# A change to a kernel

A Trainium2 kernel in raw Bass. Each change is traced through the code before it is run; then its result is given, and at the end why.

## The inputs

From the reference program:

~~~python
D_MODEL = 1024
BATCH = 1
SEQ = 256
DEPTH = 2
HEAD_DIM = 64
N_HEADS = 4
BRANCH_WIDTH = N_HEADS * HEAD_DIM
N_BRANCHES = 4
Q_BLOCK = 128
RMS_EPS = 1e-6
DSW_PATTERNS = ((128, 1), (512, 4), (2048, 16))
MLA_Q_RANK = 192
MLA_KV_RANK = 128
MLA_NOPE_DIM = 64
MLA_ROPE_DIM = 32
MLA_V_DIM = 64
ROPE_THETA = 10000.0
NSA_CMP_BLOCK = 32
NSA_CMP_STRIDE = 16
NSA_CMP_HIDDEN = 128
NSA_SEL_BLOCK = 64
NSA_TOP_N = 16
NSA_WINDOW = 512
NSA_KV_DIM = 64
NSA_FORCE_SCORE = 1e9
N_ALIBI_HEADS = 8
D_IN = sum(w for _, w in IN_SPLITS)
N_MIXERS = 2
N_ATTN_LAYERS = (DEPTH + 1) // 2
N_RWKV_LAYERS = DEPTH // 2
DA_HEADS = 8
DA_HEAD_DIM = D_MODEL // (2 * DA_HEADS)
DA_QBLOCK = 128
RMS_EPS_2 = 1e-5
RW_HEAD = 64
RW_HEADS = D_MODEL // RW_HEAD
RW_DECAY_LORA = max(32, int(round(1.8 * D_MODEL ** 0.5 / 32)) * 32)
RW_AAA_LORA = max(32, int(round(1.8 * D_MODEL ** 0.5 / 32)) * 32)
RW_MV_LORA = max(32, int(round(1.3 * D_MODEL ** 0.5 / 32)) * 32)
RW_GN_EPS = 64e-5
MOE_GROUPS = 4
def setup_inputs(seed=0):
    out = dict(first_inputs(seed))
    for name, value in second_inputs(seed + 1).items():
        if name != "x":
            out[name + "_2"] = value
    return out
def setup_inputs(seed=0):
    import zlib
    import numpy as np
    out = dict(_drawn_inputs(seed))
    spreads = {}
    factors = {'mla_q_norm': 7.563,
     'mla_kv_norm': 4.418,
     'nsa_b1': 8.0,
     'nsa_b2': 6.786,
     'b_merge': 8.0,
     'attn_subln_g_2': 6.259,
     'rw_w1_2': 8.0,
     'rw_w2_2': 8.0,
     'rw_a0_2': 5.66,
     'rw_k_k_2': 8.0,
     'rw_k_a_2': 7.034,
     'rw_lnx_g_2': 22.492,
     'rw_lnx_b_2': 24.318,
     'moe_rg_b_2': 8.0,
     'moe_re_b_2': 8.0}
    for name, (base, spread) in spreads.items():
        noise = np.random.default_rng([zlib.crc32(name.encode()), seed]).standard_normal(out[name].shape)
        drawn = base * np.exp(spread * noise) if base else spread * noise
        out[name] = __import__('jax').numpy.asarray(drawn.astype(out[name].dtype))
    for name, factor in factors.items():
        out[name] = (out[name] * factor).astype(out[name].dtype)
    return out
~~~

## The kernel

This version passes the check below. Parts that the changes do not touch are left out, as marked.

~~~python
import math
from contextlib import ExitStack
import numpy as np
import concourse.bass as bass
from concourse import mybir
F = mybir.dt.float32
ALU = mybir.AluOpType
ACT = mybir.ActivationFunctionType
AX = mybir.AxisListType.X
ADD, SUB, MUL, MAX, MIN = ALU.add, ALU.subtract, ALU.mult, ALU.max, ALU.min
P = 128
S = 256
D = 1024
NT = 2
KT = 8
L1 = 2
RING = 4
MORE = 2
CAP = 64
SLOT = 4096
NEG = -1e30
E = 32
ALPHA = 4.0 ** 0.25
HORD = (0, 2, 1, 3)
def tables():
    s = 2.0 ** -(np.arange(8) + 1.0)
    sl_a, sl_c = s[0::2], s[1::2]
    t = np.arange(S)
    dist = t[:, None] - t[None, :]
    cnt = np.zeros((S, S))
    for win, dil in ((128, 1), (512, 4), (2048, 16)):
        cnt += (dist >= 0) & (dist % dil == 0) & (dist <= win)
    lc = np.where(cnt > 0, np.log(np.maximum(cnt, 1)), NEG)
    causal = np.where(dist >= 0, 0.0, NEG)
    out = {}
    def per_tile(name, full):
        for tt in range(NT):
            w = P * (tt + 1)
            out[f"{name}{tt}"] = full[:, tt * P:(tt + 1) * P, :w].transpose(1, 0, 2).reshape(P, 4 * w)
    per_tile("ba", np.stack([np.where(cnt > 0, lc - sl_a[h] * dist, NEG) for h in HORD]))
    per_tile("bc", np.stack([np.where(dist >= 0, -sl_c[h] * dist, NEG) for h in HORD]))
    per_tile("cz", np.stack([causal] * 4))
    dc = t[:, None] - (np.arange(15) * 16 + 31)[None, :]
# ... lines 44 to 47 left out
    for tt in range(NT):
# ... lines 49 to 54 left out
    for name, f in (("cos", np.cos), ("sin", np.sin)):
        v = f(ang).transpose(1, 0, 2)
        v = np.repeat(v[:, :, None, :], 4, axis=2).reshape(P, 8, 16)
        out[name] = np.concatenate([v, v], axis=1).reshape(P, 256)
    out["idn"] = np.eye(P)
    i = np.arange(P)
    out["upp"] = (i[:, None] > i[None, :]).astype(float)
# ... lines 62 to 75 left out
    out["iog"] = np.tile(np.arange(4.0), (P, 1))
    out["ios"] = np.tile(np.arange(64.0), (P, 1))
    out["ioe"] = np.tile(np.arange(32.0), (P, 1))
    out["rst"] = np.tile((np.arange(S) % 64 != 0).astype(float), (P, 1))
    return {k: np.ascontiguousarray(v, np.float32) for k, v in out.items()}
FIRST_TABLES = ("ba0", "ba1", "bc0", "bc1", "cm0", "cm1", "st0", "cos", "sin", "upp")
class Queue:
    def __init__(self, name, sem, chained):
        self.name, self.sem, self.chained = name, sem, chained
        self.items, self.n, self.first = [], 0, []
    def add(self, fn, waits=(), inc=1, chain=None):
        waits = list(waits) + self.first
        self.first = []
        if (self.chained if chain is None else chain) and self.n:
            waits.append((self.sem, self.n))
        self.items.append((fn, waits, self.sem if inc else None, 1))
        self.n += 1 if inc else 0
        return (self.sem, self.n)
    def dma(self, out, in_, sem, waits=()):
        self.items.append((lambda e: e.dma_start(out, in_), list(waits) + self.first, sem, 16))
        self.first = []
    def last(self):
        return (self.sem, self.n)
    def ago(self, k):
        return (self.sem, self.n - k)
    def wait_for(self, eng, waits, seen):
        for w in waits:
            w = w() if callable(w) else w
            if w is None:
                continue
            s, v = w
            if v > seen.get(id(s), 0) and not (s is self.sem and not self.chained):
                eng.wait_ge(s, v)
                seen[id(s)] = v
    def split(self, flag, waits):
        self.outer, self.n0 = self.items, self.n
        self.items = []
        self.fl = (flag, list(waits) + self.first)
        self.first = []
    def other(self):
        self.yes, self.n1 = self.items, self.n
        self.items, self.n = [], self.n0
    def join(self):
        assert self.n == self.n1, (self.name, self.n - self.n0, self.n1 - self.n0)
        self.outer.append((self.fl[0], self.fl[1], (self.yes, self.items), None))
        self.items = self.outer
    def emit(self, eng, items=None, seen=None):
        seen = {} if seen is None else seen
        for fn, waits, sem, by in self.items if items is None else items:
            self.wait_for(eng, waits, seen)
            if by is None:
# ... lines 127 to 135 left out
            if sem is not None:
                ins.then_inc(sem, by)
class Chunk:
    def __init__(self, ap, tok):
        self.ap, self.tok, self.free = ap, tok, None
def program(nc, T, out, stop=None, dump=None):
    tabs = tables()
    with ExitStack() as ctx:
        def sb(name, w, parts=P):
            return ctx.enter_context(nc.sbuf_tensor(name, [parts, w], F))[:, :]
        def sem(name):
            return ctx.enter_context(nc.semaphore(name))
        V = Queue("vector", sem("sv"), True)
        A = Queue("scalar", sem("sa"), True)
        G = Queue("gpsimd", sem("sg"), True)
        M = Queue("tensor", sem("sm"), False)
        W = Queue("sync", sem("sw"), False)
        queues = (V, A, G, M, W)
        psum = [ctx.enter_context(nc.psum_tensor(f"ps{i}", [P, 1024], F))[:, :] for i in range(4)]
        pfree = [[] for _ in range(4)]
        pnext = [0]
        def ps():
            i = pnext[0] % 4
            pnext[0] += 1
            return i, psum[i]
        def tt(q, o, a, b, op, *w, **k):
            return q.add(lambda e: e.tensor_tensor(o, a, b, op), w, **k)
        def ts(q, o, a, s1, s2, op0, op1, *w, **k):
            if op1 is None:
                return q.add(lambda e: e.tensor_scalar(o, a, s1, None, op0), w, **k)
            return q.add(lambda e: e.tensor_scalar(o, a, s1, s2, op0, op1), w, **k)
        def stt(o, a, s, b, op0, op1, *w, **k):
            return V.add(lambda e: e.scalar_tensor_tensor(out=o, in0=a, scalar=s, in1=b, op0=op0, op1=op1), w, **k)
        def red(o, a, op, *w, **k):
            return V.add(lambda e: e.tensor_reduce(o, a, AX, op), w, **k)
        def rec(o, a, *w, **k):
            return V.add(lambda e: e.reciprocal(o, a), w, **k)
        def cp(q, o, a, *w, **k):
            if q is A:
                return q.add(lambda e: e.activation(o, a, ACT.Copy), w, **k)
            return q.add(lambda e: e.tensor_copy(o, a), w, **k)
        def act(o, a, f, *w, bias=None, scale=1.0, acc=None, **k):
            kw = {"scale": scale}
            if bias is not None:
                kw["bias"] = bias
            if acc is not None:
                kw["accum_out"] = acc
            return A.add(lambda e: e.activation(o, a, f, **kw), w, **k)
        def ms(q, o, v, *w):
            return q.add(lambda e: e.memset(o, v), w)
        def mm(lst, *w):
            tok = None
            for n, (o, l, r, s0, s1) in enumerate(lst):
                end = n == len(lst) - 1
                tok = M.add(lambda e, o=o, l=l, r=r, s0=s0, s1=s1:
                            e.matmul(o, l, r, start=s0, stop=s1, skip_group_check=True),
                            w if n == 0 else (), inc=1 if end else 0)
            return tok
        def tr(lst, *w):
            tok = None
            for n, (o, i, idt) in enumerate(lst):
                end = n == len(lst) - 1
                tok = M.add(lambda e, o=o, i=i, idt=idt: e.transpose(o, i, idt), w if n == 0 else (),
                            inc=1 if end else 0)
            return tok
        def barrier():
            toks = [q.last() for q in queues if q.n and q is not W]
            for q in (V, A, G, M):
                q.first += [t for t in toks if t[0] is not q.sem]
        def bc(ap, shape):
            return ap.to_broadcast(shape)
        ring = [sb(f"ring{i}", SLOT) for i in range(RING)]
        rsem = [sem(f"sr{i}") for i in range(RING + MORE)]
        rcount = [0] * (RING + MORE)
        rwait = [None] * (RING + MORE)
        order = list(range(RING))
        def lend(aps, waits):
            for m, ap in enumerate(aps):
                ring.append(ap)
                rwait[RING + m] = list(waits)
                order.insert(0, RING + m)
        def give_back():
            del ring[RING:]
            order[:] = [k for k in order if k < RING]
        def load(*parts):
            k = order.pop(0)
            order.append(k)
            old = rwait[k]
            for j, (dst, src) in enumerate(parts):
                waits = []
                if j == 0 and old is not None:
                    waits = old if isinstance(old, list) else [lambda: old.free]
                W.dma(dst(ring[k]), src, rsem[k], waits)
                rcount[k] += 16
            rwait[k] = c = Chunk(ring[k], (rsem[k], rcount[k]))
            return c
        def cols(w, kt=KT):
            return lambda s: s[:, 0:kt * w].rearrange("p (k n) -> p k n", k=kt)
        def wsrc(ap, c0, w):
            return ap.rearrange("(k p) n -> p k n", p=P)[:, :, c0:c0 + w]
        def load_cols(ap, c0, w):
            c = load((cols(w, ap.shape[0] // P), wsrc(ap, c0, w)))
            c.v = c.ap[:, 0:ap.shape[0] // P * w].rearrange("p (k n) -> p k n", n=w)
            return c
# ... lines 240 to 245 left out
        apos = [0]
        def carve(w):
            a = arena[:, apos[0]:apos[0] + w]
            apos[0] += w
            assert apos[0] <= 21900, apos[0]
            return a
        s_c, s_f = sem("s_c"), sem("s_f")
        nload = {id(s_c): 0, id(s_f): 0}
        def start_load(dst, src, s=s_f):
            A.dma(dst, src, s)
            nload[id(s)] += 16
        tab = {}
# ... lines 258 to 273 left out
        def rows_in(i):
            w = [lnfree[0]] if lnfree[0] else []
            G.dma(lnr[0], T["lrows"][i], s_ln[0], w)
            nln[0] += 16
            return lnr[0], (s_ln[0], nln[0])
# ... lines 279 to 307 left out
        idn = tab["idn"]
        VO, RO = vec_layout(), row_layout()
        def vcol(name, k=0, parts=slice(0, P)):
            o = VO[name] + k
            return vec[parts, o:o + 1]
        def rrow(name, w, off=0):
            o = RO[name] + off
            return row[:, o:o + w]
        sm_pos = [0]
        def sml(w):
            if sm_pos[0] + w > 256:
                sm_pos[0] = 0
            o = sm_pos[0]
            sm_pos[0] += w
            return small[:, o:o + w]
        def rms_scale(ss, n, eps, *w):
            t = ts(V, ss, ss, 1.0 / n, eps, MUL, ADD, *w)
            t = act(ss, ss, ACT.Sqrt, t)
            return rec(ss, ss, t)
# ... lines 327 to 346 left out
        def proj_T(lhs, rhs, nk, outs, *w):
            lst = []
            for o, c in outs:
                for k in range(nk):
                    lst.append((o, lhs[:, k, c], rhs[:, k, :], k == 0, k == nk - 1))
            return mm(lst, *w)
        def proj_tok(lhs, rhs, nk, o, c, *w):
            lst = []
            for t in range(NT):
                for k in range(nk):
                    lst.append((o[t], lhs[:, k, t * P:(t + 1) * P], rhs[:, k, c], k == 0, k == nk - 1))
            return mm(lst, *w)
        def silu(dst, src, tmp, *w):
            act(tmp, src, ACT.Sigmoid, *w)
            return tt(V, dst, src, tmp, MUL, A.last())
        def two(p, w):
            return p.rearrange("p (a n) -> p a n", a=2)[:, :, 0:w]
        Sb, Pb, PTb = ([carve(512), carve(1024)] for _ in range(3))
        base_first = apos[0]
        def scores4(t, score, SL, scale, bias, guard, *w):
            i, p = ps()
            tok = mm(score(p), *w, *pfree[i])
            s_ = Sb[t][:, 0:4 * SL]
            e = stt(s_.rearrange("p (a n) -> p a n", a=2), two(p, 2 * SL), scale,
                    bias.rearrange("p (a n) -> p a n", a=2), MUL, ADD, tok, A.last())
            pfree[i] = [e]
            mx = sml(4)
            red(mx, s_.rearrange("p (u n) -> p u n", u=4), MAX)
            ts(V, mx, mx, -1.0, 1e29 if guard else None, MUL, MIN if guard else None)
            return mx
        def exps4(t, mx, SL, guard):
            sm = sml(4)
            p4 = Pb[t][:, 0:4 * SL].rearrange("p (u n) -> p u n", u=4)
            e = V.last()
            for u in range(4):
                act(p4[:, u, :], Sb[t][:, u * SL:(u + 1) * SL], ACT.Exp, e, M.last(), bias=mx[:, u:u + 1],
                    acc=sm[:, u:u + 1])
            return p4, sm, A.last()
        def sums4(sm, tok, guard):
            if guard:
                ts(V, sm, sm, 1e-30, None, MAX, None, tok)
            return rec(sm, sm, tok)
# ... lines 389 to 417 left out
        def dmp(name, ap):
            if dump is not None and name in dump:
                s_ = sem(f"s_d{name}")
                W.dma(dump[name], ap, s_, [q.last() for q in (V, A, G, M) if q.n])
                dumps.append((s_, 16))
                for q in (V, A, G, M):
                    q.first.append((s_, 16))
        dumps = []
        def first_layer(l):
# ... lines 427 to 442 left out
            win = T["w_in"][l]
            def tok_major(c, w, c0=0):
                i, p = ps()
                o = p.rearrange("p (t n) -> p t n", t=NT)
                tok = proj_tok(hT, c.v, KT, [o[:, t, 0:w] for t in range(NT)], slice(c0, c0 + w),
                               c.tok, *hTok, *pfree[i])
                return i, two(p, w), tok
            def gate_of(i, src, tok, g):
                e = silu(g, src, tmp[:, 0:512].rearrange("p (t n) -> p t n", t=NT), tok, V.last())
                pfree[i] = [e]
            def heads_T(c, c0, dsts):
                i, p = ps()
                tok = proj_T(c.v, hT, KT, [(p[:, n * 256:(n + 1) * 256], slice(c0 + n * P, c0 + (n + 1) * P))
                                           for n in range(2 * len(dsts))], c.tok, *hTok, *pfree[i])
                for n, d in enumerate(dsts):
                    e = cp(A, d, p[:, n * 512:(n + 1) * 512].rearrange("p (j s) -> p j s", j=2), tok, M.last())
                pfree[i] = [e]
                return e
            def score_qk(q, k, t):
                SL = P * (t + 1)
                def go(p):
                    return [(p[:, hh * 512 + j * SL:hh * 512 + (j + 1) * SL],
                             q[64 * hh:64 * hh + 64, j, t * P:(t + 1) * P],
                             k(hh, j)[:, 0:SL], True, True) for j in range(2) for hh in range(2)]
                return go
            def merge_gate(b, half, dst):
                c = load_cols(T["w_merge"][l, b], 512 * half, 512)
                def step(m):
                    i, p = ps()
                    tok = proj_T(c.v, hT, KT, [(p[:, n * 256:(n + 1) * 256], slice((2 * m + n) * P, (2 * m + n + 1) * P))
                                               for n in range(2)], c.tok, *pfree[i])
                    if m:
                        c.free = M.last()
                    for n in range(2):
                        k = 2 * m + n
                        act(dst[:, k * 256:(k + 1) * 256], p[:, n * 256:(n + 1) * 256], ACT.Sigmoid, tok,
                            bias=vcol("bm", 32 * l + 8 * b + 4 * half + k))
                    pfree[i] = [A.last()]
                return step
            gates_left = [(b, half) for b in range(3) for half in range(2)]
            def fill():
                b, half = gates_left.pop(0)
                step = merge_gate(b, half, sgates[b][:, 1024 * half:1024 * half + 1024])
                step(0)
                step(1)
            def finish_branch(b, gated=False):
                if not gated:
                    tt(V, y, y, gate, MUL)
                i, p = ps()
                tok = tr([(p[:, k * 256 + t * P:k * 256 + t * P + P], y[:, t, k * P:(k + 1) * P], idn)
                          for k in range(2) for t in range(NT)], V.last(), *pfree[i])
                pfree[i] = [cp(A, yT[b], p[:, 0:512].rearrange("p (k s) -> p k s", k=2), tok)]
            def y4(t):
                return y[:, t, :].rearrange("p (h n) -> p h n", h=4)
# ... lines 497 to 594 left out
            def score_b(t):
                SL = P * (t + 1)
                tk = slice(t * P, (t + 1) * P)
                def go(p):
                    lst = []
                    for j in range(2):
                        for hh in range(2):
                            o = p[:, hh * 512 + j * SL:hh * 512 + (j + 1) * SL]
                            lst.append((o, qT[64 * hh:64 * hh + 64, j, tk], kT[64 * hh:64 * hh + 64, j, 0:SL], True, False))
                            lst.append((o, rT[:, 0, tk], krm[:, 2 * j + hh, 0:SL], False, True))
                    return lst
                return go
# ... lines 607 to 691 left out
                def score_c(p, tk=tk):
                    return [(p[:, hh * 512 + j * 32:hh * 512 + j * 32 + 32], qT[64 * hh:64 * hh + 64, j, tk],
                             kcd[64 * hh:64 * hh + 64, :], True, True) for j in range(2) for hh in range(2)]
# ... lines 695 to 823 left out
        def final_norm():
            r, rt = rows_in(0)
            ss = sml(2)
            for t in range(NT):
                act(hb[:, t, :], x[:, t, :], ACT.Square, acc=ss[:, t:t + 1])
            rms_scale(ss, D, 1e-6, A.last())
            for t in range(NT):
                lnfree[0] = stt(x[:, t, :], x[:, t, :], ss[:, t:t + 1], r[:, 0, :], MUL, MUL, rt)
# ... lines 832 to 849 left out
        def diff_attention():
# ... lines 851 to 890 left out
            def score(g, t):
                SL = P * (t + 1)
                def go(p):
                    return [(p[:, cc * 512 + hl * SL:cc * 512 + (hl + 1) * SL],
                             qT[64 * cc:64 * cc + 64, 2 * g + hl, t * P:(t + 1) * P],
                             kT[64 * cc:64 * cc + 64, 2 * g + hl, 0:SL], True, True)
                            for hl in range(2) for cc in range(2)]
                return go
            def front(g, t):
                SL = P * (t + 1)
                mx = scores4(t, score(g, t), SL, 0.125, tab[f"cz{t}"], False, *toks)
                return exps4(t, mx, SL, False)
            def back(g, t, p4, ri, tok):
                SL = P * (t + 1)
                sums4(ri, tok, False)
                ts(V, ri[:, 2:4], ri[:, 2:4], lneg, None, MUL, None)
                s4 = Sb[t][:, 0:4 * SL].rearrange("p (u n) -> p u n", u=4)
                tt(V, s4, p4, bc(ri.unsqueeze(2), [P, 4, SL]), MUL)
                a = Sb[t][:, 0:2 * SL]
                e = tt(V, a, a, Sb[t][:, 2 * SL:4 * SL], ADD)
                i, p = ps()
                tok = tr([(p[:, n * P:(n + 1) * P], a[:, n * P:(n + 1) * P], idn) for n in range(2 * (t + 1))],
                         e, *pfree[i])
                pt = PTb[t][:, 0:2 * SL]
                e = cp(A, pt, p[:, 0:2 * SL], tok)
                pfree[i] = [e]
                i, p = ps()
                lst = []
                for hl in range(2):
                    for s in range(t + 1):
                        n = hl * (t + 1) + s
                        h = 2 * g + hl
                        lst.append((p[:, hl * P:(hl + 1) * P], pt[:, n * P:(n + 1) * P], v[:, s, h * P:(h + 1) * P], s == 0, s == t))
                tok = mm(lst, e, *pfree[i])
                pfree[i] = [cp(A, o[:, t, 2 * g * P:(2 * g + 2) * P], p[:, 0:256], tok)]
# ... lines 926 to 931 left out
            back(*units[-1], *got[units[-1]])
            o8 = o.rearrange("p t (h n) -> p (t h) n", h=8)
            h8 = hb.rearrange("p t (h n) -> p (t h) n", h=8)
            ss = sml(16)
            tt(V, h8, o8, o8, MUL, A.last())
            red(ss, h8, ADD)
            rms_scale(ss, 128, 1e-5)
            tt(V, o8, o8, bc(ss.unsqueeze(2), [P, 16, 128]), MUL)
            tt(V, o8, o8, bc(sub.unsqueeze(1), [P, 16, 128]), MUL)
            e = to_T(o, oT, V.last())
            out_proj(T["attn_w_o_2"][0], oT, 1, *e)
        def out_proj(w, srcT, lni, *wt):
            i0, p0 = ps()
            i1, p1 = ps()
            pp = (p0, p1)
            for half in range(2):
                c = load_cols(w, 512 * half, 512)
                tok = proj_tok(srcT, c.v, KT, [pp[t][:, 512 * half:512 * half + 512] for t in range(NT)], slice(0, 512),
                               c.tok, *wt, *pfree[i0], *pfree[i1])
                c.free = M.last()
            e = layer_norm(lambda t: pp[t], lni, tok)
            pfree[i0] = pfree[i1] = [e]
            barrier()
        def route(l, gates, sel):
            xe = to_T(x, hT, V.last())
            i, p = ps()
            tok = proj_tok(hT, rw36[:, l], KT, [p[:, t * 512:t * 512 + 36] for t in range(NT)], slice(0, 36), *xe, *pfree[i])
            lo = carve(72).rearrange("p (t n) -> p t n", t=NT)
            e = tt(V, lo, two(p, 36), bc(rrow("mb", 36, 36 * l).unsqueeze(1), [P, 2, 36]), ADD, tok)
            pfree[i] = [e]
            gl, el = lo[:, :, 0:4], lo[:, :, 4:36]
            ex = carve(64).rearrange("p (t n) -> p t n", t=NT)
            eq = carve(64).rearrange("p (t n) -> p t n", t=NT)
            k1 = carve(64).rearrange("p (t n) -> p t n", t=NT)
            mx, gp, ix, m1, m2 = (carve(2) for _ in range(5))
            def col(a, n):
                return bc(a.unsqueeze(2), [P, 2, n])
            def first_of(dst, val, n, iota, m):
                tt(V, eq[:, :, 0:n], val, col(m, n), ALU.is_ge)
                ts(V, eq[:, :, 0:n], eq[:, :, 0:n], -1000.0, 1000.0, MUL, ADD)
                tt(V, eq[:, :, 0:n], eq[:, :, 0:n], bc(iota.unsqueeze(1), [P, 2, n]), ADD)
                red(ix, eq[:, :, 0:n], MIN)
                tt(V, dst, bc(iota.unsqueeze(1), [P, 2, n]), col(ix, n), ALU.is_equal)
            red(mx, gl, MAX)
            g4 = ex[:, :, 0:4]
            tt(V, g4, gl, col(mx, 4), SUB)
            act(g4, g4, ACT.Exp, V.last())
            red(gp, g4, ADD, A.last())
            rec(gp, gp)
            oh = carve(8).rearrange("p (t n) -> p t n", t=NT)
            first_of(oh, gl, 4, tab["iog"], mx)
            ts(V, oh, oh, -2 * NEG, NEG, MUL, ADD)
            oh8 = bc(oh.rearrange("p t g -> p (t g)").unsqueeze(2), [P, 8, 8])
            el8 = lambda a: a.rearrange("p t (g n) -> p (t g) n", g=4)
            em = carve(64).rearrange("p (t n) -> p t n", t=NT)
            ec = carve(64).rearrange("p (t n) -> p t n", t=NT)
            cp(V, ec, el)
            tt(V, el8(em), el8(ec), oh8, MIN)
            red(m1, em, MAX)
            o1 = k1
            first_of(o1, em, 32, tab["ioe"], m1)
            e2 = carve(64).rearrange("p (t n) -> p t n", t=NT)
            stt(e2.rearrange("p t n -> p (t n)"), o1.rearrange("p t n -> p (t n)"), 2 * NEG, em.rearrange("p t n -> p (t n)"), MUL, ADD)
            red(m2, e2, MAX)
            o2 = ex
            first_of(o2, e2, 32, tab["ioe"], m2)
            tt(V, m2, m2, m1, SUB)
            act(m2, m2, ACT.Exp, V.last())
            ts(V, m1, m2, 1.0, None, ADD, None, A.last())
            rec(m1, m1)
            tt(V, m1, m1, gp, MUL)
            tt(V, m2, m2, m1, MUL)
            tt(V, sel, o1, o2, ADD)
            tt(V, o1, o1, col(m1, 32), MUL)
            tt(V, o2, o2, col(m2, 32), MUL)
            tt(V, gates, o1, o2, ADD)
        def moe(l, lni):
            apos[0] = 0
            acc = mT.rearrange("p k s -> p (k s)").rearrange("p (t d) -> p t d", t=NT)
            gates = carve(64).rearrange("p (t n) -> p t n", t=NT)
            sel = carve(64).rearrange("p (t n) -> p t n", t=NT)
            pos = carve(64).rearrange("p (t n) -> p t n", t=NT)
            flag = carve(16).bitcast(mybir.dt.int32)
            pad = carve(1)
            xe = carve(4096).rearrange("p (k n) -> p k n", k=KT)
            gu = [carve(512), carve(512)]
            hs_ = [carve(256).rearrange("p (k n) -> p k n", k=4) for _ in range(2)]
            sg = [carve(256).rearrange("p (k n) -> p k n", k=4) for _ in range(2)]
            oh, og = carve(1024), carve(1024)
            ogT = carve(256)
            yb = carve(1024)
            hid = [carve(1024), carve(1024)]
            dsg = carve(1024)
            lend([carve(SLOT) for _ in range(MORE)], [q.last() for q in (V, A, G, M)])
            scratch = apos[0]
            route(l, gates, sel)
            apos[0] = scratch
            dmp(f"g{l}", gates)
            ms(V, acc, 0.0)
            i, p = ps()
            tok = mm([(p[:, 0:32], tab["st1"], sel[:, 0, :], True, True),
                      (p[:, 32:64], tab["st1"], sel[:, 1, :], True, False),
                      (p[:, 32:64], tab["one"], sel[:, 0, :], False, True),
                      (p[:, 64:96], tab["one"], sel[:, 0, :], True, False),
                      (p[:, 64:96], tab["one"], sel[:, 1, :], False, True)], V.last(), *pfree[i])
            ts(V, pos, sel, -1000.0, 1000.0, MUL, ADD)
            tt(V, pos, pos, p[:, 0:64].rearrange("p (t n) -> p t n", t=NT), ADD, tok)
            cnt = sml(16)
            red(cnt, p[:, 64:96].rearrange("p (q a) -> p q a", a=2), MAX)
            pfree[i] = [V.last()]
            ts(V, cnt, cnt, CAP + 0.5, None, ALU.is_gt, None)
            fl = cp(V, flag, cnt)
            oh4 = oh.rearrange("p (t e n) -> p (t e) n", t=NT, e=8)
            og4 = og.rearrange("p (t e n) -> p (t e) n", t=NT, e=8)
            barrier()
            pg, pt = psum[2], psum[3]
            for pr in range(E // 2):
                if pr % 4 == 0:
                    e8 = slice(2 * pr, 2 * pr + 8)
                    for t in range(NT):
                        o8 = oh[:, 512 * t:512 * t + 512].rearrange("p (e n) -> p e n", e=8)
                        g8 = og[:, 512 * t:512 * t + 512].rearrange("p (e n) -> p e n", e=8)
                        tt(V, o8, bc(pos[:, t, e8].unsqueeze(2), [P, 8, CAP]), bc(tab["ios"].unsqueeze(1), [P, 8, CAP]),
                           ALU.is_equal, M.last())
                        tt(V, g8, o8, bc(gates[:, t, e8].unsqueeze(2), [P, 8, CAP]), MUL)
                    for k2 in range(4):
                        buf = (pg, pt)[k2 % 2]
                        lst = [(buf[:, 512 * m:512 * m + 512], x[:, t, (2 * k2 + m) * P:(2 * k2 + m + 1) * P],
                                oh[:, 512 * t:512 * t + 512], t == 0, t == 1) for m in range(2) for t in range(NT)]
                        tok = mm(lst, V.last(), A.last())
                        cp((A, V)[k2 % 2], xe[:, 2 * k2:2 * k2 + 2, :].rearrange("p k n -> p (k n)"), buf, tok)
                    v_prev, a_prev = V.last(), A.last()
                    v_hid = V.last()
                else:
                    v_hid, v_prev, a_prev = V.ago(4), V.last(), A.last()
                gu_c, dn_c = [], []
                for a in range(2):
                    wg = T["moe_w_gu_2"][l, 2 * pr + a]
                    gu_c.append([load_cols(wg, 0, 512), load_cols(wg, 512, 512)])
                for a in range(2):
                    dn_c.append(load_cols(T["moe_w_down_2"][l, 2 * pr + a], 0, D))
                m0 = M.n
                for q in (V, A, M):
                    q.split(flag[0:1, pr:pr + 1], [fl])
                for a in range(2):
                    c0, c1 = gu_c[a]
                    lst = [(dst[:, n * 256:(n + 1) * 256], c.v[:, k, n * P:(n + 1) * P], hT[:, k, :], k == 0, k == KT - 1)
                           for dst, c in ((pg, c0), (pt, c1)) for n in range(4) for k in range(KT)]
                    tok = mm(lst, c0.tok, c1.tok, v_hid, a_prev)
                    act(dsg, pg, ACT.Sigmoid, tok, V.last())
                    tt(V, hid[a], dsg, pg, MUL, A.last())
                    v_hid = tt(V, hid[a], hid[a], pt, MUL)
                    for c in gu_c[a]:
                        c.free = M.last()
                for a in range(2):
                    h3 = hid[a].rearrange("p (k s) -> p k s", k=4)
                    for t in range(NT):
                        tok = mm([(psum[t][:, n * 512:(n + 1) * 512], h3[:, k, t * P:(t + 1) * P],
                                   dn_c[a].v[:, k, n * 512:(n + 1) * 512], k == 0, k == 3) for n in range(2) for k in range(4)],
                                 dn_c[a].tok, v_hid if a == 0 else V.ago(1 - t), v_prev)
                        stt(acc[:, t, :], psum[t], gates[:, t, 2 * pr + a:2 * pr + a + 1], acc[:, t, :], MUL, ADD, tok)
                mm([(pg[0:1, 0:1], idn[:, 0:1], idn[:, 0:1], True, True)], V.last())
                for _ in range(4):
                    act(pad[0:1], tab["one"][0:1, 0:1], ACT.Copy)
                for q in (V, A, M):
                    q.other()
                if pr % 4:
                    v_hid = (V.sem, V.n - 4)
                else:
                    v_hid = v_prev
                for a in range(2):
                    c0, c1 = gu_c[a]
                    n0 = (2 * (pr % 4) + a) * CAP
                    o = pg[:, 512 * a:512 * a + 512]
                    lst = [(o[64 * m:64 * m + 64, :], xe[:, k, n0:n0 + CAP], c.v[:, k, :], k == 0, k == KT - 1)
                           for k in range(KT) for m, c in enumerate((c0, c1))]
                    tok = mm(lst, c0.tok, c1.tok, v_hid, a_prev)
                    cp(A, gu[a], o, tok)
                for a in range(2):
                    o = pt[:, 512 * a:512 * a + 512]
                    tok = tr([(o[:, k * P:(k + 1) * P], gu[a][:, k * P:(k + 1) * P], idn) for k in range(4)], A.ago(1 - a))
                    o4 = o.rearrange("p (k n) -> p k n", k=4)
                    act(sg[a], o4[:, :, 0:64], ACT.Sigmoid, tok)
                    tt(V, sg[a], sg[a], o4[:, :, 0:64], MUL, A.last())
                    tt(V, hs_[a], sg[a], o4[:, :, 64:128], MUL)
                tok = tr([(psum[1][:, t * P:(t + 1) * P], og[:, 512 * t + 128 * (pr % 4):512 * t + 128 * (pr % 4) + 128], idn)
                          for t in range(NT)], v_prev)
                cp(A, ogT, psum[1][:, 0:256], tok)
                lst = [(pg[64 * a:64 * a + 64, n * 512:(n + 1) * 512], hs_[a][:, k, :], dn_c[a].v[:, k, n * 512:(n + 1) * 512],
                        k == 0, k == 3) for n in range(2) for k in range(4) for a in range(2)]
                tok = mm(lst, dn_c[0].tok, dn_c[1].tok, V.last())
                cp(A, yb, pg, tok)
                lst = [(psum[t][:, n * 512:(n + 1) * 512], ogT[:, t * P:(t + 1) * P], yb[:, n * 512:(n + 1) * 512], True, True)
                       for t in range(NT) for n in range(2)]
                tok = mm(lst, A.last())
                for t in range(NT):
                    tt(V, acc[:, t, :], acc[:, t, :], psum[t], ADD, tok)
                for _ in range(2):
                    ms(V, pad[0:1], 0.0)
                for q in (V, A, M):
                    q.join()
                for a in range(2):
                    for c in gu_c[a]:
                        c.free = (M.sem, m0 + 1 + a)
                    dn_c[a].free = M.last()
            give_back()
            for k in range(4):
                pfree[k] = [V.last(), A.last()]
            dmp(f"moe{l}", acc)
            layer_norm(lambda t: acc[:, t, :], lni)
            barrier()
        def rwkv():
            apos[0] = 0
            def big():
                return carve(2048).rearrange("p (k s) -> p k s", k=KT)
            def flat(a):
                return a.rearrange("p k s -> p (k s)")
            rT, kT, kk, aT, Lc = (big() for _ in range(5))
            vt = carve(2048).rearrange("p (t n) -> p t n", t=NT)
            gt = carve(2048).rearrange("p (t n) -> p t n", t=NT)
            bon = carve(32).rearrange("p (t h) -> p t h", t=NT)
            pc = carve(32).rearrange("p (k c) -> p k c", k=KT)
            st = carve(512).rearrange("p (k n) -> p k n", k=KT)
            mark = apos[0]
            xx, xm, lw = (big() for _ in range(3))
            lo1 = carve(512)
            xe = to_T(x, hT, V.last())
            ts(V, xx[:, :, 0:1], hT[:, :, 0:1], -1.0, None, MUL, None, *xe)
            tt(V, xx[:, :, 1:S], hT[:, :, 0:S - 1], hT[:, :, 1:S], SUB)
            def mix(i):
                for k in range(KT):
                    stt(xm[:, k, :], xx[:, k, :], vcol("mu", 8 * i + k), hT[:, k, :], MUL, ADD, M.last())
                return V.last()
            for n, d in ((0, rT), (1, kT)):
                xw = mix(n)
                for half in range(2):
                    c = load_cols(T["rw_w_rkv_2"][0, n], 512 * half, 512)
                    i, p = ps()
                    tok = proj_T(c.v, xm, KT, [(p[:, m * 256:(m + 1) * 256], slice(m * P, (m + 1) * P)) for m in range(4)],
                                 c.tok, xw, *pfree[i])
                    c.free = M.last()
                    pfree[i] = [cp(A, d[:, 4 * half:4 * half + 4, :], p.rearrange("p (k s) -> p k s", k=4), tok)]
            xw = mix(2)
            for half in range(2):
                c = load_cols(T["rw_w_rkv_2"][0, 2], 512 * half, 512)
                i, p = ps()
                o3 = p.rearrange("p (t n) -> p t n", t=NT)
                tok = proj_tok(xm, c.v, KT, [o3[:, t, :] for t in range(NT)], slice(0, 512), c.tok, xw, *pfree[i])
                c.free = M.last()
                pfree[i] = [cp(A, vt[:, :, 512 * half:512 * half + 512], o3, tok)]
            c = load((cols(288), T["lora1"].rearrange("(k p) n -> p k n", p=P)))
# ... lines 1183 to 1201 left out
            tok = mm(lst, xw, *pfree[i])
            c.free = M.last()
            sg = xx[:, 0:2, :]
            act(sg[:, 0, :], p[:, 0:256], ACT.Sigmoid, tok, V.last())
# ... lines 1206 to 1213 left out
            for base, dst, bias in ((0, lw, "w0"), (64, aT, "a0")):
                for half in range(2):
# ... lines 1216 to 1221 left out
                    pfree[i] = [e]
            c2.free = M.last()
            ts(V, flat(lw), flat(lw), -math.exp(-0.5), None, MUL, None, A.last())
            for k in range(KT):
# ... lines 1226 to 1261 left out
            B = {n: carve(1024) for n in ("X", "Y", "ak", "rb", "rk")}
# ... lines 1263 to 1267 left out
            def u3(a):
                return a.rearrange("p (u n) -> p u n", u=16)
            def hs(u):
                return 64 * (u // 8), u % 8
            def each(p, lhs, rhs, start=True, stop=True):
                return [(p[64 * c:64 * c + 64, u * 64:(u + 1) * 64], lhs[64 * c:64 * c + 64, u * 64:(u + 1) * 64],
                         rhs[64 * c:64 * c + 64, u * 64:(u + 1) * 64], start, stop) for u in range(16) for c in range(2)]
            def mask(k):
                return bc(tab[k].unsqueeze(1), [P, 16, 64])
            def prod(lhs, rhs, *w):
                i, p = ps()
                tok = mm(each(p, lhs, rhs), *w, *pfree[i])
                return i, p, tok
            for t in range(NT):
                def pair(l_, r_):
                    i, p = ps()
                    lst = []
                    for c in range(2):
                        tk = slice(t * P + 64 * c, t * P + 64 * c + 64)
                        for k in range(KT):
                            for hh in range(2):
                                b = 64 * hh
                                lst.append((p[64 * c:64 * c + 64, hh * 512 + k * 64:hh * 512 + (k + 1) * 64],
                                            l_[b:b + 64, k, tk], r_[b:b + 64, k, tk], True, True))
                    return i, p, mm(lst, V.last(), *pfree[i])
# ... lines 1293 to 1329 left out
                def vu(c, u):
                    hh, k = u // 8, u % 8
                    return vtt[64 * c:64 * c + 64, hh, k, :]
                def blk_(a, c, u):
                    return a[64 * c:64 * c + 64, u * 64:(u + 1) * 64]
# ... lines 1335 to 1419 left out
        def _(eng):
            W.emit(eng)
        @block.gpsimd
        def _(eng):
            G.emit(eng)
        @block.scalar
        def _(eng):
            A.emit(eng)
        @block.tensor
        def _(eng):
            M.emit(eng)
        @block.vector
        def _(eng):
            V.emit(eng)
_VECS = (("norm_g", 16), ("qn", 4), ("kvn", 2), ("nb1", 4), ("nb2", 2), ("bm", 64), ("mu", 48), ("w0", 8), ("a0", 8),
         ("kk", 8), ("ka", 8), ("rk", 8))
_ROWS = (("subln", 128), ("lam", 256), ("mb", 72), ("nb2v", 128))
def vec_layout():
    o, out = 0, {}
    for n, w in _VECS:
        out[n] = o
        o += w
    return out
def row_layout():
    o, out = 0, {}
    for n, w in _ROWS:
        out[n] = o
        o += w
    return out
def layout(i):
    def colmaj(a):
        return np.ascontiguousarray(a.reshape(-1, P).T)
# ... lines 1452 to 1465 left out
    rows = np.tile(np.concatenate([r[n] for n, _ in _ROWS])[None], (P, 1))
# ... lines 1467 to 1469 left out
    lrows = np.stack([np.tile(np.stack(p)[None], (P, 1, 1)) for p in pairs])
# ... lines 1471 to 1485 left out
def kernel(**inputs):
    import concourse.bacc as bacc
    from concourse.bass_utils import run_bass_kernel_spmd
    arrays = layout({k: np.asarray(a) for k, a in inputs.items()})
    nc = bacc.Bacc("TRN2", target_bir_lowering=False, num_devices=1)
    T = {k: nc.dram_tensor(f"in_{k}", a.shape, mybir.dt.from_np(a.dtype), kind="ExternalInput").ap() for k, a in arrays.items()}
    out = nc.dram_tensor("out", (1, S, D), F, kind="ExternalOutput").ap()
    program(nc, T, out)
    r = run_bass_kernel_spmd(nc, [{f"in_{k}": a for k, a in arrays.items()}], core_ids=[0])
    return r.results[0]["out"]
~~~

## The check

Each version is built for the chip and then run in the instruction-level simulator with its race detector on. The run must end, and the outputs must be finite and agree with the reference within bounds. A version can fail by a data race, a semaphore race, a deadlock, NaN or inf, wrong values, a read of memory that it has not written, or a refusal by the build. The simulator fills memory that was never written with NaN and refuses most reads of bytes that still belong to an earlier tile. The race detector takes semaphore waits and drains, with what follows from them, as order. Queue order serves between TensorE's matmuls and transposes, except in the row-tile case below; on another engine it does not order a compute instruction's write after an earlier compute instruction's read, whatever the distance. It also counts as data races, when nothing orders them, two engines on one PSUM bank and 32-partition quadrant, reads included; two matmuls from different row tiles of one tiling mode into one bank and quadrant; and two Pool instructions in which different Q7 cores both read or both write the same 16 partitions, the cores being counted from each operand's start partition. A wait on an engine's compute instruction covers its earlier compute instructions. Most reads of SBUF or PSUM bytes last written under another tensor's name are refused, padding included.

## Change 1, to the kernel above

~~~diff
--- before.py
+++ after.py
@@ -15,7 +15,7 @@
 KT = 8
 L1 = 2
 RING = 4
-MORE = 2
+MORE = 3
 CAP = 64
 SLOT = 4096
 NEG = -1e30
@@ -1013,19 +1013,22 @@
             pos = carve(64).rearrange("p (t n) -> p t n", t=NT)
             flag = carve(16).bitcast(mybir.dt.int32)
             pad = carve(1)
-            xe = carve(4096).rearrange("p (k n) -> p k n", k=KT)
+            xe = [carve(1024) for _ in range(2)]
+            ogT = [carve(256) for _ in range(2)]
+            oh, og = carve(256), carve(256)
+            scratch = apos[0]
             gu = [carve(512), carve(512)]
             hs_ = [carve(256).rearrange("p (k n) -> p k n", k=4) for _ in range(2)]
             sg = [carve(256).rearrange("p (k n) -> p k n", k=4) for _ in range(2)]
-            oh, og = carve(1024), carve(1024)
-            ogT = carve(256)
             yb = carve(1024)
+            end = apos[0]
+            apos[0] = scratch
             hid = [carve(1024), carve(1024)]
             dsg = carve(1024)
+            apos[0] = end
             lend([carve(SLOT) for _ in range(MORE)], [q.last() for q in (V, A, G, M)])
-            scratch = apos[0]
+            apos[0] = scratch
             route(l, gates, sel)
-            apos[0] = scratch
             dmp(f"g{l}", gates)
             ms(V, acc, 0.0)
             i, p = ps()
@@ -1041,29 +1044,28 @@
             pfree[i] = [V.last()]
             ts(V, cnt, cnt, CAP + 0.5, None, ALU.is_gt, None)
             fl = cp(V, flag, cnt)
-            oh4 = oh.rearrange("p (t e n) -> p (t e) n", t=NT, e=8)
-            og4 = og.rearrange("p (t e n) -> p (t e) n", t=NT, e=8)
             barrier()
             pg, pt = psum[2], psum[3]
+            oh4, og4 = (a.rearrange("p (t e n) -> p t e n", t=NT, e=2) for a in (oh, og))
+            def places(pr, *w):
+                pr = min(pr, E // 2 - 1)
+                e2 = slice(2 * pr, 2 * pr + 2)
+                tt(V, oh4, bc(pos[:, :, e2].unsqueeze(3), [P, 2, 2, CAP]),
+                   bc(tab["ios"].unsqueeze(1).unsqueeze(1), [P, 2, 2, CAP]), ALU.is_equal, *w)
+                tt(V, og4, oh4, bc(gates[:, :, e2].unsqueeze(3), [P, 2, 2, CAP]), MUL)
+            def gather(pr, buf, buf2, *w):
+                lst = [(buf[:, k * P:(k + 1) * P], x[:, t, k * P:(k + 1) * P], oh[:, t * P:(t + 1) * P], t == 0, t == 1)
+                       for k in range(KT) for t in range(NT)]
+                tok = mm(lst, *w)
+                tok2 = tr([(buf2[:, t * P:(t + 1) * P], og[:, t * P:(t + 1) * P], idn) for t in range(NT)])
+                d = xe[pr % 2]
+                cp(A, d[:, 0:512], buf[:, 0:512], tok)
+                cp(V, d[:, 512:1024], buf[:, 512:1024], tok)
+                cp(A, ogT[pr % 2], buf2[:, 0:256], tok2)
+                places(pr + 1, tok2)
+            places(0)
+            gather(0, psum[0], psum[1], V.last())
             for pr in range(E // 2):
-                if pr % 4 == 0:
-                    e8 = slice(2 * pr, 2 * pr + 8)
-                    for t in range(NT):
-                        o8 = oh[:, 512 * t:512 * t + 512].rearrange("p (e n) -> p e n", e=8)
-                        g8 = og[:, 512 * t:512 * t + 512].rearrange("p (e n) -> p e n", e=8)
-                        tt(V, o8, bc(pos[:, t, e8].unsqueeze(2), [P, 8, CAP]), bc(tab["ios"].unsqueeze(1), [P, 8, CAP]),
-                           ALU.is_equal, M.last())
-                        tt(V, g8, o8, bc(gates[:, t, e8].unsqueeze(2), [P, 8, CAP]), MUL)
-                    for k2 in range(4):
-                        buf = (pg, pt)[k2 % 2]
-                        lst = [(buf[:, 512 * m:512 * m + 512], x[:, t, (2 * k2 + m) * P:(2 * k2 + m + 1) * P],
-                                oh[:, 512 * t:512 * t + 512], t == 0, t == 1) for m in range(2) for t in range(NT)]
-                        tok = mm(lst, V.last(), A.last())
-                        cp((A, V)[k2 % 2], xe[:, 2 * k2:2 * k2 + 2, :].rearrange("p k n -> p (k n)"), buf, tok)
-                    v_prev, a_prev = V.last(), A.last()
-                    v_hid = V.last()
-                else:
-                    v_hid, v_prev, a_prev = V.ago(4), V.last(), A.last()
                 gu_c, dn_c = [], []
                 for a in range(2):
                     wg = T["moe_w_gu_2"][l, 2 * pr + a]
@@ -1071,63 +1073,65 @@
                 for a in range(2):
                     dn_c.append(load_cols(T["moe_w_down_2"][l, 2 * pr + a], 0, D))
                 m0 = M.n
+                v_all, a_all = V.last(), A.last()
+                v_in = V.ago(4) if pr else v_all
                 for q in (V, A, M):
                     q.split(flag[0:1, pr:pr + 1], [fl])
+                v_hid = v_in
                 for a in range(2):
                     c0, c1 = gu_c[a]
                     lst = [(dst[:, n * 256:(n + 1) * 256], c.v[:, k, n * P:(n + 1) * P], hT[:, k, :], k == 0, k == KT - 1)
                            for dst, c in ((pg, c0), (pt, c1)) for n in range(4) for k in range(KT)]
-                    tok = mm(lst, c0.tok, c1.tok, v_hid, a_prev)
+                    tok = mm(lst, c0.tok, c1.tok, v_hid, a_all)
                     act(dsg, pg, ACT.Sigmoid, tok, V.last())
                     tt(V, hid[a], dsg, pg, MUL, A.last())
                     v_hid = tt(V, hid[a], hid[a], pt, MUL)
-                    for c in gu_c[a]:
-                        c.free = M.last()
+                if pr + 1 < E // 2:
+                    gather(pr + 1, psum[0], psum[1], v_all)
+                a_xe, v_xe = A.last(), V.last()
                 for a in range(2):
                     h3 = hid[a].rearrange("p (k s) -> p k s", k=4)
                     for t in range(NT):
                         tok = mm([(psum[t][:, n * 512:(n + 1) * 512], h3[:, k, t * P:(t + 1) * P],
                                    dn_c[a].v[:, k, n * 512:(n + 1) * 512], k == 0, k == 3) for n in range(2) for k in range(4)],
-                                 dn_c[a].tok, v_hid if a == 0 else V.ago(1 - t), v_prev)
+                                 dn_c[a].tok, a_xe, v_xe if a == 0 else V.ago(1))
                         stt(acc[:, t, :], psum[t], gates[:, t, 2 * pr + a:2 * pr + a + 1], acc[:, t, :], MUL, ADD, tok)
-                mm([(pg[0:1, 0:1], idn[:, 0:1], idn[:, 0:1], True, True)], V.last())
+                for _ in range(2):
+                    mm([(pg[0:1, 0:1], idn[:, 0:1], idn[:, 0:1], True, True)], V.last())
                 for _ in range(4):
                     act(pad[0:1], tab["one"][0:1, 0:1], ACT.Copy)
                 for q in (V, A, M):
                     q.other()
-                if pr % 4:
-                    v_hid = (V.sem, V.n - 4)
-                else:
-                    v_hid = v_prev
+                xp = xe[pr % 2].rearrange("p (k n) -> p k n", k=KT)
                 for a in range(2):
                     c0, c1 = gu_c[a]
-                    n0 = (2 * (pr % 4) + a) * CAP
                     o = pg[:, 512 * a:512 * a + 512]
-                    lst = [(o[64 * m:64 * m + 64, :], xe[:, k, n0:n0 + CAP], c.v[:, k, :], k == 0, k == KT - 1)
+                    lst = [(o[64 * m:64 * m + 64, :], xp[:, k, a * CAP:(a + 1) * CAP], c.v[:, k, :], k == 0, k == KT - 1)
                            for k in range(KT) for m, c in enumerate((c0, c1))]
-                    tok = mm(lst, c0.tok, c1.tok, v_hid, a_prev)
+                    tok = mm(lst, c0.tok, c1.tok, v_in, a_all)
                     cp(A, gu[a], o, tok)
+                a_gu = A.last()
+                if pr + 1 < E // 2:
+                    gather(pr + 1, pt, psum[1], v_all)
                 for a in range(2):
-                    o = pt[:, 512 * a:512 * a + 512]
-                    tok = tr([(o[:, k * P:(k + 1) * P], gu[a][:, k * P:(k + 1) * P], idn) for k in range(4)], A.ago(1 - a))
+                    o = psum[0][:, 512 * a:512 * a + 512]
+                    tok = tr([(o[:, k * P:(k + 1) * P], gu[a][:, k * P:(k + 1) * P], idn) for k in range(4)], a_gu, v_all)
                     o4 = o.rearrange("p (k n) -> p k n", k=4)
                     act(sg[a], o4[:, :, 0:64], ACT.Sigmoid, tok)
                     tt(V, sg[a], sg[a], o4[:, :, 0:64], MUL, A.last())
                     tt(V, hs_[a], sg[a], o4[:, :, 64:128], MUL)
-                tok = tr([(psum[1][:, t * P:(t + 1) * P], og[:, 512 * t + 128 * (pr % 4):512 * t + 128 * (pr % 4) + 128], idn)
-                          for t in range(NT)], v_prev)
-                cp(A, ogT, psum[1][:, 0:256], tok)
-                lst = [(pg[64 * a:64 * a + 64, n * 512:(n + 1) * 512], hs_[a][:, k, :], dn_c[a].v[:, k, n * 512:(n + 1) * 512],
-                        k == 0, k == 3) for n in range(2) for k in range(4) for a in range(2)]
-                tok = mm(lst, dn_c[0].tok, dn_c[1].tok, V.last())
-                cp(A, yb, pg, tok)
-                lst = [(psum[t][:, n * 512:(n + 1) * 512], ogT[:, t * P:(t + 1) * P], yb[:, n * 512:(n + 1) * 512], True, True)
-                       for t in range(NT) for n in range(2)]
-                tok = mm(lst, A.last())
-                for t in range(NT):
-                    tt(V, acc[:, t, :], acc[:, t, :], psum[t], ADD, tok)
-                for _ in range(2):
-                    ms(V, pad[0:1], 0.0)
+                v_hs = V.last()
+                for n in range(2):
+                    h = slice(n * 512, (n + 1) * 512)
+                    tok = mm([(pg[64 * a:64 * a + 64, h], hs_[a][:, k, :], dn_c[a].v[:, k, h], k == 0, k == 3)
+                              for k in range(4) for a in range(2)], dn_c[0].tok, dn_c[1].tok, v_hs)
+                    cp(A, yb[:, h], pg[:, h], tok)
+                for n in range(2):
+                    h = slice(n * 512, (n + 1) * 512)
+                    tok = mm([(psum[n][:, 512 * t:512 * t + 512], ogT[pr % 2][:, t * P:(t + 1) * P], yb[:, h], True, True)
+                              for t in range(NT)], A.ago(1 - n))
+                    for t in range(NT):
+                        tt(V, acc[:, t, h], acc[:, t, h], psum[n][:, 512 * t:512 * t + 512], ADD, tok)
                 for q in (V, A, M):
                     q.join()
                 for a in range(2):
~~~

### Trace

1. Hunks in order.
 - `MORE` goes 2 to 3: one more lent slot, `rsem`, `rcount` and `rwait`.
 - `moe` carving: `xe` becomes two of 1024, `ogT` two of 256, `oh` and `og` 256 each. `hid` and `dsg` now overlay `gu`, `hs_`, `sg` and `yb`. `route` carves from the same `scratch`.
 - New `places` and `gather`; a prologue for pair 0 on psum[0] and psum[1]; the every-fourth-pair block goes.
 - New tokens `v_all`, `a_all`, `v_in`.
 - Yes branch: gather of pr+1 through psum[0] and psum[1], new waits on the down projection, two padding matmuls.
 - Other branch: gather through `pt` and psum[1], transposes through psum[0], down projection and scatter in halves, padding memsets gone.

2. Arena. 64*3+16+1 = 209; `xe` to 2257; `ogT` to 2769; `oh`, `og` to 3281, which is `scratch`. `gu` ends at 4305, `hs_` at 4817, `sg` at 5329, `yb` at 6353. The overlay: `hid[0]` 3281-4305, `hid[1]` to 5329, `dsg` to 6353, exactly `end`. Three slots of 4096 end at 18641, under 21900. `route` takes 474 words, 3281 to 3755, clear of the lent slots, so early loads into those cannot hit it. All is one arena tensor, so no foreign name arises.

3. Shapes in `places`. `pos[:, :, e2]` is [P,2,2], broadcast to [P,2,2,64]; `ios` likewise. Does this fit tensor_tensor? It is three free dims; the Trainium skill's "DVE: scalar operands" page gives the instruction three 3-D patterns, and its SBUF page counts partitions separately. It fits. Column of `oh` is t*128+e*64+n, so `oh[:, t*P:(t+1)*P]` is both experts of tile t. `gather` writes feature block k at k*128, and `xp[:, k, a*CAP:...]` picks expert a. The values agree with the old layout.

4. Gather accumulation: psum[0] columns k*128, four groups per bank in sequence, each start then stop before the next start. By the skill's PSUM page a start clears only bits, so finished groups keep their data.

5. Do the counts match at `join`?
 - Yes branch without gather: M 2+4+2 = 8; A 2+4 = 6; V 4+4 = 8.
 - Other: M 2+2+2+2 = 8; A 2+2+2 = 6; V 4+4 = 8.
 - Gather adds M 2, A 2, V 3 to both, for pr 0 to 14; pr 15 adds it to neither.
 The assert holds for V, A and M.

6. Ring. Six loads per pair, seven slots. Load j of pair pr reuses load j-1 of pair pr-1, or for j = 0 the last load of pair pr-2. Every free token belongs to an earlier pair, so W cannot wait on a later one. `c.free = (M.sem, m0 + 1 + a)`: in both branches the first two M increments are the gate/up groups of a = 0 and 1, and the gather comes after. Slots are not released early. `dn_c` is freed at the pair's last M increment. One semaphore per slot holds.

7. Prologue. V writes `oh`, `og` for 0; the matmul waits V.last(). A copies bank 0 of psum[0], V bank 1, each after tok: different banks. `ogT[0]` is copied after tok2. `places(1, tok2)` rewrites `oh` and `og` only after the matmuls and transposes read them.

8. What does `v_in` = V.ago(4) cover at pr = 1? After a yes pair the last four V instructions are the `stt`s, after an other pair the four acc adds. The one before is `places`' og write, or the last `hs_` write. Either way the V copy into `xe[pr%2]` and all V reads of pg and pt are covered. A's half of `xe`, `ogT` and its reads of pg, pt are in `a_all`. The V operations still outstanding read psum[0] and psum[1], while the new group writes pg and pt.

9. Yes branch, middle pair. Group a = 1 waits `v_hid`, which followed A's read of pg. Gather waits `v_all`, so older V reads of psum[0] and psum[1] are over; `a_all` was already awaited by M. `xe[(pr+1)%2]` was last read by M in pair pr-1; the copies wait a later M token. Down projection a = 0 waits `a_xe`, `v_xe`, so the copies out of psum[0] and psum[1] are done. For a = 1, t = 0, V.ago(1) is the stt of (0,0), the reader of psum[0]; for t = 1 it is the stt of (0,1), the reader of psum[1]. Both right. At pr = 15 `v_xe` is just `v_hid`.

10. Other branch. pg banks: a = 0 in bank 0, a = 1 in bank 1; A copying bank 0 does not meet M in bank 1. Gather into pt waits `v_all`; pt readers of the previous pair are covered by step 8. The transposes into psum[0] wait `a_gu` and `v_all`. A's sigmoid reads bank a, then V reads it after A.last(); during A's bank 1 read V is on bank 0. `v_hs` closes psum[0] before the scatter. Does the scatter into psum[1] await A's `ogT` copy? A.ago(0) at n = 1 is the second `yb` copy, and already A.ago(1) at n = 0 is later than the `ogT` copy. Closed. pg halves: A reads bank 0 while M writes bank 1. V reads psum[0] while M writes psum[1]. The half matmuls keep column tiles at partitions 0 and 64, disjoint quadrants, with full K rows: no row-tile conflict.

11. The overlay across branches.
 - Yes after other: A writes `dsg` over `yb` after tok, later than M's scatter. V writes `hid[0]` over `gu` after A.last(), behind that tok. `hid[1]` over `hs_`, `sg` is behind it too.
 - Other after yes: A writes `gu` after an M token that follows all down-projection reads of `hid`; V's reads of `hid` and `dsg` are in `v_in`, awaited by M. `sg` by A comes after transposes; V writes `hs_` after A.last(). `yb` comes after later M tokens.
 All ordered.

12. Removed memsets and early `c.free`: the memsets were count padding only, and `free` is assigned after `join`, before emission evaluates the lambda. The two padding matmuls wait V.last(), which follows A's reads of pg. The branch code of emit and `layer_norm` are left out; x's last gather read is covered by V's `places` wait on tok2.

13. Weighing. No cycle: M gather, then A and V copies, then M down or transposes, each waiting only backward. No fault was found. The riskiest new access is `hid`/`dsg` sharing bytes with `gu`/`yb` across pairs of different kinds, closed by A's wait on `tok` and V's wait on `A.last()`, with M's `v_in, a_all` in the other direction. The forecast is a pass; the remaining doubt is in unprinted lines.

Verdict before the run: it passes the check (chance of passing: 88 in 100).

### Result

The version passed the check.

## Why change 1 passed

A near version failed with a data race:

~~~text
PsumBankConflict: PSUM bank conflict (core 0): PE WRITE(ps0) and the earlier DVE READ(ps0) both use PSUM bank 0, partitions 0-31, and nothing orders them: the earlier instruction is DVE instruction #607 and engine PE is only synchronized with DVE instructions through #606.
Prior Instruction I-19959 : DVE TensorTensor wait:S[sv]>=606 out=[dt.float32@mT_set:[[2048, 128], [1, 512]]] in=[dt.float32@mT_set:[[2048, 128], [1, 512]], dt.float32@ps0_set:[[1024, 128], [1, 512]]] op=AluOpType.add  update:S[sv]++1
[cut]
~~~

From that version to this one:

~~~diff
--- before.py
+++ after.py
@@ -1116,5 +1116,5 @@
                 for a in range(2):
                     o = psum[0][:, 512 * a:512 * a + 512]
-                    tok = tr([(o[:, k * P:(k + 1) * P], gu[a][:, k * P:(k + 1) * P], idn) for k in range(4)], a_gu)
+                    tok = tr([(o[:, k * P:(k + 1) * P], gu[a][:, k * P:(k + 1) * P], idn) for k in range(4)], a_gu, v_all)
                     o4 = o.rearrange("p (k n) -> p k n", k=4)
                     act(sg[a], o4[:, :, 0:64], ACT.Sigmoid, tok)
~~~

The easiest place to break is the last pair, `pr` = 15, in the `q.other()` branch. There the gather guarded by `if pr + 1 < E // 2` is skipped. In every earlier pair, `gather(pr + 1, pt, psum[1], v_all)` makes TensorE wait for all of the previous pair's Vector work before the transposes write `psum[0]`. Without it, after a pair that took the same branch, the newest Vector token TensorE has waited for is `v_in`, which is `V.ago(4)`; its other waits there are on scalar and weight-load tokens.

The last four Vector instructions of an earlier pair that took the same branch are the `acc` adds. The first of them reads bank 0 of `psum[0]`. Adding `v_all` to the transposes' own waits covers all four.

The near version lacked that token. Its message fits: the DVE add #607 reads ps0 and updates `mT`, and PE is synchronized only through #606, the instruction just before the four adds. The conflicting write is likely the `a` = 0 transpose at `pr` = 15, since the message does not name the pair.

The message supplies the deciding rule: two engines on one PSUM bank and the same partitions need an order. The skill's PSUM page agrees, reads included, and says such an overlap raises `PSUM_COLLISION` on the chip. Whether these two would overlap in time there is not run.

The trace in hindsight. Step 10 decided it: "The transposes into psum[0] wait a_gu and v_all." Step 8 had already shown that `V.ago(4)` leaves readers of `psum[0]` and `psum[1]` outstanding. Neither step says that at `pr` = 15, after a pair that took the same branch, this token is the only one covering the `psum[0]` readers before the transposes; `v_hs` comes later, before the scatter. Step 9 looks at pair 15 in the yes branch only, and step 13 names the overlay as the riskiest access instead.

The arena sums (3281, 6353, 18641), the 474 words of `route` and the join counts 8, 6 and 8 recount correctly.

The pass settles the build's acceptance of the 3-D operands and of both branches' counts. Step 12 set aside the unprinted branch code of `emit` and `layer_norm`.

To carry over. When a step that carries a wait is skipped in the last loop trip, check that each later PSUM write in that trip still waits for the previous trip's readers, counting exactly which instructions a token such as `V.ago(4)` leaves out.
